# A change to a kernel

A Trainium2 kernel in Tile for eight cores. Each change is traced through the code before it is run; then its result is given, and at the end why.

## The inputs

From the reference program:

~~~python
D_MODEL = 1024
BATCH = 1
SEQ = 1024
DEPTH = 1
D_MIX = D_MODEL
CONV_GROUPS = 4
CONV_WIDTH = D_MIX // 4
CONV_K = 3
SB_HEADS = 6
SB_HEAD_DIM = 64
SB_WIDTH = SB_HEADS * SB_HEAD_DIM
SB_BLOCK = 128
GLA_HEADS = 4
GLA_WIDTH = D_MIX - CONV_WIDTH - SB_WIDTH
GLA_DV = GLA_WIDTH // GLA_HEADS
GLA_DK = GLA_DV // 2
GLA_KEY_WIDTH = GLA_HEADS * GLA_DK
GLA_GATE_RANK = 16
GLA_GATE_NORM = 16.0
GLA_CHUNK = 64
PROJ_SIZES = (CONV_WIDTH, CONV_WIDTH, CONV_WIDTH,
              SB_WIDTH, SB_WIDTH, SB_WIDTH,
              GLA_KEY_WIDTH, GLA_KEY_WIDTH, GLA_WIDTH, GLA_WIDTH, GLA_GATE_RANK)
D_PROJ = 3 * CONV_WIDTH + 3 * SB_WIDTH + 2 * GLA_KEY_WIDTH + 2 * GLA_WIDTH + GLA_GATE_RANK
N_EXPERTS = 16
N_GROUPS = 4
EXPERTS_PER_GROUP = N_EXPERTS // N_GROUPS
TOP_K = 2
D_EXPERT = 512
ALPHA = (2 * DEPTH) ** 0.25
BETA = (8 * DEPTH) ** -0.25
LN_EPS = 1e-5
RMS_EPS = 1e-6
kernel_name = "hybrid_conv_sb_gla_grouped_moe_deepnorm"
_drawn_inputs = setup_float32
def setup_float32(seed: int = 0) -> dict:
    key = jax.random.key(0)
    ks = jax.random.split(key, 20)
    f32 = jnp.float32
    nrm = lambda k, shape, s: jax.random.normal(k, shape, f32) * s
    x = nrm(ks[0], (BATCH, SEQ, D_MODEL), 1.0)
    w_in = nrm(ks[1], (DEPTH, D_MODEL, D_PROJ), D_MODEL ** -0.5)
    conv_w = nrm(ks[2], (DEPTH, CONV_K, CONV_WIDTH), CONV_K ** -0.5)
    conv_b = nrm(ks[3], (DEPTH, CONV_WIDTH), 0.01)
    gla_w_gate2 = nrm(ks[4], (DEPTH, GLA_GATE_RANK, GLA_KEY_WIDTH), GLA_GATE_RANK ** -0.5)
    gla_b_gate = nrm(ks[5], (DEPTH, GLA_KEY_WIDTH), 0.01)
    gla_norm_w = 1.0 + nrm(ks[6], (DEPTH, GLA_DV), 0.01)
    w_out = nrm(ks[7], (DEPTH, D_MIX, D_MODEL), D_MIX ** -0.5 * BETA)
    ln1_g = 1.0 + nrm(ks[8], (DEPTH, D_MODEL), 0.01)
    ln1_b = nrm(ks[9], (DEPTH, D_MODEL), 0.01)
    router_w = nrm(ks[10], (D_MODEL, N_EXPERTS), D_MODEL ** -0.5)
    router_bias = nrm(ks[11], (N_EXPERTS,), 0.01)
    w1 = nrm(ks[12], (DEPTH, N_EXPERTS, D_MODEL, D_EXPERT), D_MODEL ** -0.5)
    w3 = nrm(ks[13], (DEPTH, N_EXPERTS, D_MODEL, D_EXPERT), D_MODEL ** -0.5)
    w2 = nrm(ks[14], (DEPTH, N_EXPERTS, D_EXPERT, D_MODEL), D_EXPERT ** -0.5 * BETA)
    ln2_g = 1.0 + nrm(ks[15], (DEPTH, D_MODEL), 0.01)
    ln2_b = nrm(ks[16], (DEPTH, D_MODEL), 0.01)
    return {"x": x, "w_in": w_in, "conv_w": conv_w, "conv_b": conv_b,
            "gla_w_gate2": gla_w_gate2, "gla_b_gate": gla_b_gate, "gla_norm_w": gla_norm_w,
            "w_out": w_out, "ln1_g": ln1_g, "ln1_b": ln1_b,
            "router_w": router_w, "router_bias": router_bias,
            "w1": w1, "w3": w3, "w2": w2, "ln2_g": ln2_g, "ln2_b": ln2_b}
def setup_float32(seed=0):
    import zlib
    import numpy as np
    out = dict(_drawn_inputs(seed))
    spreads = {}
    factors = {'conv_b': 6.544, 'gla_b_gate': 7.431, 'gla_norm_w': 5.377, 'ln2_g': 5.728, 'ln2_b': 5.715}
    for name, (base, spread) in spreads.items():
        noise = np.random.default_rng([zlib.crc32(name.encode()), seed]).standard_normal(out[name].shape)
        drawn = base * np.exp(spread * noise) if base else spread * noise
        out[name] = __import__('jax').numpy.asarray(drawn.astype(out[name].dtype))
    for name, factor in factors.items():
        out[name] = (out[name] * factor).astype(out[name].dtype)
    return out
def setup_inputs():
    return {k: jnp.asarray(v).astype(jnp.bfloat16) for k, v in setup_float32(0).items()}
~~~

## The kernel

This version passes the check below. Parts that the changes do not touch are left out, as marked.

~~~python
import math
import numpy as np
import ml_dtypes
import concourse.bass as bass
from concourse import mybir
from concourse.libnrt import PhysicalAddress, get_dma_mask_from_physical
from concourse.replica_groups import logical_to_physical_core_id
bf = mybir.dt.bfloat16
f32 = mybir.dt.float32
u32 = mybir.dt.uint32
ALU = mybir.AluOpType
ACT = mybir.ActivationFunctionType
AX = mybir.AxisListType
RG = [list(range(8))]
ALPHA = 2 ** 0.25
CAP = 160
TAIL = CAP - 128
LIM = CAP
SPL = 704
PIECES = [(0, slice(0, 256)), (0, slice(256, 512)), (1, slice(0, 320)), (1, slice(320, 512))]
def input_shard_spec():
    return {}
def _const_table():
# ... lines 24 to 27 left out
    def add(name, a):
        cols[name] = (sum(x.shape[1] for x in parts), a.shape[1])
        parts.append(a.astype(np.float32))
    add("lneg", -(p >= f).astype(np.float32))
    add("oneneg", -np.ones((128, 128)))
    add("rst8", np.broadcast_to(np.tile((np.arange(8) > 0), 2)[None], (128, 16)))
    add("ones", np.ones((128, 128)))
    add("mgla", ((p <= f) & (p // 64 == f // 64)))
    add("slots", np.broadcast_to(np.arange(CAP)[None], (128, CAP)))
    idx = np.zeros((128, 8, 3))
    idx[:, :, 0] = np.arange(128)[:, None]
    idx[:, :, 1] = 128 * np.arange(8)[None]
    idx[:, :, 2] = 1
    add("idx", idx.reshape(128, 24))
    comb = np.zeros((128, 3))
    comb[0:2, 0:2] = 1
    comb[2, 1] = -4096
    comb[3:5, 2] = 1
    add("comb", comb)
    tie = -1e-37 * (np.arange(4)[None, :] < np.arange(4)[:, None]).astype(np.float32)
    add("tie", np.broadcast_to(np.tile(tie.reshape(1, 16), (1, 4)), (128, 64)))
    tbl = np.concatenate(parts, 1)
    return tbl.astype(ml_dtypes.bfloat16), cols
def _diag_table():
    p = np.arange(128)[:, None, None]
    r = np.arange(8)[None, :, None]
    i = np.arange(16)[None, None, :]
    return (p < 8 * i + r).astype(np.float32).astype(ml_dtypes.bfloat16)
def kernel(tc, ins, outs):
    nc = tc.nc
    V, S, P, T, SY = nc.vector, nc.scalar, nc.gpsimd, nc.tensor, nc.sync
# ... lines 59 to 70 left out
    dr = es.enter_context(tc.tile_pool(name="dr", bufs=1, space=bass.MemoryType.DRAM))
    def t(shape, dt, name, **k):
        return sb.tile(shape, dt, name=name, tag=k.pop("tag", name), **k)
    def pt(name, shape=(128, 512), dt=f32, tag="ps", bufs=7):
        return ps.tile(list(shape), dt, name=name, tag=tag, bufs=bufs)
    ET = mybir.EngineType
# ... lines 77 to 84 left out
    SY.dma_start(out=xb[:], in_=x[bass.ds(128 * pid, 128), :])
    ident = idt[:]
    def C(name):
        o, n = ccol[name]
        return ct[:, o:o + n]
# ... lines 90 to 98 left out
    def wl(eng, dst, start, n):
        eng.dma_start(out=dst, in_=w_in[:, :, bass.ds(start, n)])
# ... lines 101 to 110 left out
    SY.dma_start(out=prb[0:32, 2:5], in_=ins["conv_w"][0][:, bass.ds(32 * pid, 32)].rearrange("j p -> p j"),
                 allow_slow_non_contiguous=True)
    SY.dma_start(out=prb[0:32, 5:6], in_=ins["conv_b"][0:1, bass.ds(32 * pid, 32)].rearrange("o p -> p o"))
    for q in range(0, 8, 4):
# ... lines 115 to 127 left out
    def after(ap, j):
        SY.dma_start(out=gate_t[:, 8 * j:8 * j + 8], in_=ap)
    wz = t([128, 512], bf, "wz")
    V.memset(wz[:], 0.0)
    def warm(n, w=512, tag="ps", bufs=7):
        pp = pt("warm", tag=tag, bufs=bufs)
        for j in range(n):
            T.matmul(pp[:, 0:w], lhsT=wz[:, 0:128], rhs=wz[:, 0:w], start=True, stop=True)
    warm(7)
    xbT = t([128, 8, 128], bf, "xbT", tag="sc")
# ... lines 138 to 143 left out
    def own_T(src, dst, name):
        pp = pt(name, (128, 8, 128), bf)
        for k in range(8):
            T.transpose(pp[:, k, :], src[:, 128 * k:128 * k + 128], ident)
        S.copy(out=dst[:, 0:4, :], in_=pp[:, 0:4, :])
        V.tensor_copy(out=dst[:, 4:8, :], in_=pp[:, 4:8, :])
    def own(c, xt_):
        pp = pt(f"own{c}", (128, 3, 128))
        for k in range(8):
            for j in range(3):
                T.matmul(pp[:, j, :], lhsT=wkq[:, c, k, 128 * j:128 * j + 128], rhs=xt_[:, k, :],
                         start=(k == 0 and j == 0), stop=(k == 7), skip_group_check=True)
        return pp
    own_T(xb, xbT, "xbp")
    warm(1)
    pk = own(0, xbT)
    V.tensor_copy(out=kT[:], in_=pk[:])
    pgl = pt("pgl")
    for k in range(8):
        T.matmul(pgl[0:16, 0:128], lhsT=wgl[:, k, :], rhs=xbT[:, k, :], start=(k == 0), stop=(k == 7))
    S.copy(out=gl[:], in_=pgl[0:16, 0:128])
    warm(2)
    own_T(xo, xoT, "xop")
    warm(1)
    pq = own(1, xoT)
    V.tensor_scalar_mul(out=qA[:], in0=pq[:], scalar1=0.125)
    warm(1)
    def proj_half(wt, m, name, hf):
        pp = pt(f"{name}{hf}")
        for k in range(8):
            T.matmul(pp[0:m, :].rearrange("p (b i) -> p b i", b=4), lhsT=wt[:, k, 0:m], rhs=xT[:, k // 4, 4 * hf:4 * hf + 4, k % 4, :],
                     start=(k == 0), stop=(k == 7))
        return pp
    def proj_pair(wt, m, name):
        pps = [pt(f"{name}{hf}") for hf in range(2)]
        for kh in range(2):
            for hf in range(2):
                for k in range(4 * kh, 4 * kh + 4):
                    T.matmul(pps[hf][0:m, :].rearrange("p (b i) -> p b i", b=4), lhsT=wt[:, k, 0:m], rhs=xT[:, kh, 4 * hf:4 * hf + 4, k % 4, :],
                             start=(k == 0), stop=(k == 7))
        return pps
# ... lines 185 to 204 left out
    def values_proj(b):
        pp = pt(f"pV{b}", (128, 2, 192))
        for bb in range(2):
            for k in range(8):
                T.matmul(pp[:, bb, :], lhsT=xT[:, k // 4, b + bb, k % 4, :], rhs=wV[:, k, :],
                         start=(bb == 0 and k == 0), stop=(k == 7), skip_group_check=True)
        return pp
    def values_out(b, pp):
        if b in (2, 4):
            S.copy(out=vall[:, b:b + 2, :], in_=pp[:])
        else:
            V.tensor_copy(out=vall[:, b:b + 2, :], in_=pp[:])
    def zmm(dsts, kb, n):
        for j in range(3):
            for g in range(2):
                T.matmul(dsts[g][:, j, :], lhsT=kA[64 * g:64 * g + 64, kb, j, :],
                         rhs=qA[64 * g:64 * g + 64, j, 128 - n:128], start=(j == 0), stop=False, skip_group_check=True)
    sp = [[None] * 8 for _ in range(2)]
    Q = [[None] * 8 for _ in range(2)]
# ... lines 224 to 233 left out
        V.tensor_tensor(out=sv[:, :, 0:16], in0=sv[:, :, 0:16], in1=dmask[:].to_broadcast((128, 6, 16)), op=ALU.mult)
# ... lines 235 to 245 left out
    e1 = ExitStack()
    cc = e1.enter_context(tc.collective(replica_groups=RG, shared_outs=[glA[:], kA[:], xT[:, 0], xT[:, 1], vA[:]], sems=5))
    n_ = cc.remote_dma_broadcast_einops(kA[:].rearrange("p r j i -> p r (j i)"), kT[:].rearrange("p j i -> p (j i)"), remote_sem=cc.sems[0],
                                        repeat="R p f -> S p R f")
    cc.wait_inc(cc.sems[0], n_, acquire=[kA[:]])
    n_ = cc.remote_dma_broadcast_einops(glA[:], gl[:], remote_sem=cc.sems[1], repeat="R p f -> S p R f")
    cc.wait_inc(cc.sems[1], n_, acquire=[glA[:]])
    P.tensor_copy(out=prm[:], in_=prb[:])
    P.tensor_scalar_mul(out=prm[:, 0:1], in0=prm[:, 0:1], scalar1=-1.0)
    for j in range(3):
        P.tensor_scalar_mul(out=dw[:, j, :], in0=ident[0:32, 0:32], scalar1=prm[0:32, 2 + j:3 + j])
    for hf in range(2):
        n_ = cc.remote_dma_broadcast_einops(xT[:, hf].rearrange("p r k i -> p r (k i)"), xbT[:, 4 * hf:4 * hf + 4, :].rearrange("p k i -> p (k i)"),
                                            remote_sem=cc.sems[2 + hf], repeat="R p f -> S p R f")
        cc.wait_inc(cc.sems[2 + hf], n_, acquire=[xT[:, hf]])
    zstep(7)
    for hf in range(2):
        pp = pt(f"pg{hf}")
        T.matmul(pp[0:48, :], lhsT=wg2[:], rhs=glA[:, 4 * hf:4 * hf + 4, :].rearrange("p b i -> p (b i)"),
                 start=True, stop=True)
        S.activation(out=spg[:, 512 * hf:512 * hf + 512], in_=pp[0:48, :], func=ACT.Softplus, scale=-1.0, bias=prm[0:48, 0:1])
    V.tensor_tensor_scan(out=bc[:], data0=rst[:].rearrange("p c j -> p (c j)"), data1=spg[:], initial=0.0, op0=ALU.mult, op1=ALU.add)
    for kb in (6, 5, 4, 3, 2, 1, 0):
        zstep(kb)
# ... lines 270 to 274 left out
    S.activation(out=E_m[:], in_=bc[:], func=ACT.Exp, scale=1.0 / 16)
    S.activation(out=E_p[:], in_=bc[:], func=ACT.Exp, scale=-1.0 / 16)
    dec = t([112, 16], f32, "dec")
    P.tensor_copy(out=dec[0:48, :], in_=E_p[:].rearrange("p (c j) -> p c j", j=64)[:, :, 63])
    P.tensor_copy(out=dec[64:112, :], in_=E_p[:].rearrange("p (c j) -> p c j", j=64)[:, :, 63])
    gc = proj_pair(wC, 112, "pC")
    w_out = ins["w_out"][0]
    wo1 = t([128, 3, 1024], bf, "wo1")
    wo2 = t([128, 5, 1024], bf, "wo2")
    rwb = t([128, 8, 16], bf, "rwb")
    gbT = t([128, 2, 8], bf, "gbT")
    rbb = t([128, 16], bf, "rbb")
    lnp = t([128, 4, 1024], bf, "lnp")
    lnames = ("ln1_g", "ln1_b", "ln2_g", "ln2_b")
    w1 = t([128, 2, 8, 512], bf, "w1")
    w3 = t([128, 2, 8, 512], bf, "w3")
    w2 = t([128, 2, 4, 1024], bf, "w2")
    wdst = {"w1": w1, "w3": w3, "w2": w2}
    def wload(e, name, part=None):
        sv = ins[name][0][bass.ds(pid + 8 * e, 1)].rearrange("o (k p) f -> p (o k) f", p=128)
        kk = sv.shape[1]
        for q in range(0, kk, kk // 2) if part is None else [part * (kk // 2)]:
            SY.dma_start(out=wdst[name][:, e, q:q + kk // 2, :], in_=sv[:, q:q + kk // 2, :])
    def lnload(j):
        SY.dma_start(out=lnp[:, j, :], in_=ins[lnames[j]][0:1, :].to_broadcast((128, 1024)))
    after(kA[0:1, 0, 0, 0:8], 0)
    SY.dma_start(out=rwb[:], in_=ins["router_w"].rearrange("(k p) e -> p k e", p=128))
    for j, nm in enumerate(("ln1_g", "ln1_b")):
        SY.dma_start(out=gbT[:, j, :], in_=ins[nm][0:1, :].rearrange("o (k p) -> p (o k)", p=128), allow_slow_non_contiguous=True)
    SY.dma_start(out=rbb[:], in_=ins["router_bias"][None, :].to_broadcast((128, 16)))
    SY.dma_start(out=wo1[:], in_=w_out[256:640, :].rearrange("(k p) d -> p k d", p=128))
    for j in range(5):
        src = w_out[640:1024, :].rearrange("(R j d) c -> j R d c", j=3, d=16)[j] if j < 3 else \
            w_out[0:256, :].rearrange("(R j d) c -> j R d c", j=2, d=16)[j - 3]
        SY.dma_start(out=wo2[:, j, :], in_=src)
    lnload(0)
    lnload(1)
    qi = t([112, 1024], bf, "qi")
    ki = t([48, 1024], bf, "ki")
    ke = t([48, 16, 64], bf, "ke")
    keT = t([128, 8, 48], bf, "keT")
    sc = t([128, 8, 128], bf, "sc")
    kvS = t([112, 48, 16], f32, "kvS", tag="f2")
    st = t([112, 48, 16], bf, "st")
    dec0 = t([112, 48, 16], f32, "dec0", tag="f5")
    P.memset(dec0[:, :, 0:1], 0.0)
    P.memset(dec0[32:64, :, 1:16], 0.0)
    for o in (0, 64):
        P.tensor_copy(out=dec0[o:o + 48, :, 1:16], in_=dec[o:o + 48, 1:16].unsqueeze(1).to_broadcast((48, 48, 15)))
    P.memset(kvS[32:64, :, :], 0.0)
    ilT = t([5, 384], bf, "ilT")
    P.memset(ilT[:], 0.0)
    def g_ki(hf, pp):
        sl = slice(512 * hf, 512 * hf + 512)
        V.tensor_tensor(out=ki[:, sl], in0=pp[64:112, :], in1=E_m[:, sl], op=ALU.mult)
        V.tensor_tensor(out=ke[:, 8 * hf:8 * hf + 8, :], in0=ki[:, sl].rearrange("p (c j) -> p c j", j=64),
                        in1=dec[0:48, 8 * hf:8 * hf + 8].unsqueeze(2).to_broadcast((48, 8, 64)), op=ALU.mult)
    def g_qi(hf, pp):
        sl = slice(512 * hf, 512 * hf + 512)
        V.scalar_tensor_tensor(out=qi[0:48, sl], in0=pp[0:48, :], scalar=48 ** -0.5, in1=E_p[:, sl], op0=ALU.mult, op1=ALU.mult)
    def g_keT(hf):
        pp = pt(f"keTp{hf}", (128, 4, 48), bf)
        for b in range(4):
            c = 8 * hf + 2 * b
            T.transpose(pp[:, b, :], ke[:, c:c + 2, :].rearrange("p c j -> p (c j)"), ident[0:48, 0:48])
        V.tensor_copy(out=keT[:, 4 * hf:4 * hf + 4, :], in_=pp[:])
    def g_scores_mm(b4):
        pp = pt(f"sc{b4}", (128, 4, 128))
        for bb in range(4):
            sl = slice(128 * (4 * b4 + bb), 128 * (4 * b4 + bb) + 128)
            T.matmul(pp[:, bb, :], lhsT=ki[:, sl], rhs=qi[0:48, sl], start=True, stop=True, skip_group_check=True)
        return pp
    def g_scores_out(b4, pp):
        V.scalar_tensor_tensor(out=sc[:, 4 * b4:4 * b4 + 4, :], in0=pp[:], scalar=3e38,
                               in1=C("mgla").unsqueeze(1).to_broadcast((128, 4, 128)), op0=ALU.min, op1=ALU.mult)
    def g_qi2():
        P.tensor_copy(out=qi[64:112, :], in_=qi[0:48, :])
    def g_kv(c8):
        pp = [pt(f"kv{c8}{par}", (128, 4, 96)) for par in range(2)]
        for c in range(8 * c8, 8 * c8 + 8):
            o = 64 * (c % 2)
            T.matmul(pp[c % 2][0:48, (c % 8) // 2, :], lhsT=keT[o:o + 64, c // 2, :], rhs=vG[o:o + 64, c // 2, :], start=True, stop=True,
                     skip_group_check=True)
        for par in range(2):
            for half in range(2):
                (V.tensor_copy if par else S.copy)(out=kvS[64 * half:64 * half + 48, :, 8 * c8 + par:8 * c8 + 8:2].rearrange("p e c -> p c e"),
                       in_=pp[par][0:48, :, 48 * half:48 * half + 48])
    def g_chain():
        V.tensor_tensor_scan(out=st[:].rearrange("p e c -> p (e c)"), data0=dec0[:].rearrange("p e c -> p (e c)"),
                             data1=kvS[:].rearrange("p e c -> p (e c)"), initial=0.0, op0=ALU.mult, op1=ALU.add)
    ms = t([128, 8], f32, "ms")
    o2 = t([128, 8, 96], f32, "o2", tag="f2")
    yg0 = t([128, 8, 48], f32, "yg0")
    yg = t([128, 8, 48], bf, "yg")
    ymg = t([48, 8, 128], bf, "ymg", tag="rst")
    def g_og():
        pps = [pt(f"og{half}", (128, 8, 48)) for half in range(2)]
        for half in range(2):
            for b in range(8):
                T.matmul(pps[half][:, b, :], lhsT=sc[:, b, :], rhs=vG[:, b, 48 * half:48 * half + 48], start=(b == 0), stop=False,
                         skip_group_check=True)
        for c in range(1, 16):
            o = 64 * (c % 2)
            for half in range(2):
                ph = slice(64 * half, 64 * half + 48)
                T.matmul(pps[half][o:o + 64, c // 2, :], lhsT=qi[ph, 64 * c:64 * c + 64], rhs=st[ph, :, c - 1],
                         start=False, stop=(c >= 14), skip_group_check=True)
        return pps
    def g_norm(pp):
        for half in (1, 0):
            S.activation(out=o2[:, :, 48 * half:48 * half + 48], in_=pp[half][:], func=ACT.Square)
        V.tensor_reduce(out=ms[:], in_=o2[:], axis=AX.X, op=ALU.add)
        V.tensor_tensor(out=yg0[:], in0=pp[0][:], in1=sg[:], op=ALU.mult)
        S.activation(out=ms[:], in_=ms[:], func=ACT.Ln, scale=1.0 / 96, bias=eps6[:, 0:1])
        S.activation(out=ms[:], in_=ms[:], func=ACT.Exp, scale=-0.5)
    def g_scale(hf):
        hs = slice(4 * hf, 4 * hf + 4)
        V.tensor_tensor(out=yg[:, hs, :], in0=yg0[:, hs, :], in1=ms[:, hs].unsqueeze(2).to_broadcast((128, 4, 48)), op=ALU.mult)
    def g_fin(hf):
        pp = pt(f"ygT{hf}", (48, 4, 128), bf)
        for bb in range(4):
            T.transpose(pp[:, bb, :], yg[:, 4 * hf + bb, :], ident)
        src = pp[:].rearrange("p b (i r) -> p r (b i)", r=8)
        (S.copy if hf else V.tensor_copy)(out=ymg[:, :, 64 * hf:64 * hf + 64], in_=src)
    hb = t([64, 1024], f32, "hb", tag="f0")
    u = t([32, 1026], bf, "u")
# ... lines 401 to 403 left out
    def c_in(hf, pp):
        sl = slice(512 * hf, 512 * hf + 512)
        S.copy(out=hb[:, sl], in_=pp[0:64, :])
        V.tensor_tensor(out=u[:, 2 + 512 * hf:514 + 512 * hf], in0=pp[64:96, :], in1=hb[0:32, sl], op=ALU.mult)
    def c_taps(hf):
        pp = pt(f"cv{hf}")
        for j in range(3):
            T.matmul(pp[0:32, :], lhsT=dw[:, j, :], rhs=u[:, 2 - j + 512 * hf:514 - j + 512 * hf], start=(j == 0), stop=(j == 2))
        return pp
    def c_out(hf, pp):
        V.scalar_tensor_tensor(out=ymc[:, :, 64 * hf:64 * hf + 64].rearrange("p r i -> p i r"), in0=pp[0:32, :].rearrange("p (i r) -> p i r", r=8),
                               scalar=prm[0:32, 5:6], in1=hb[32:64, 512 * hf:512 * hf + 512].rearrange("p (i r) -> p i r", r=8),
                               op0=ALU.add, op1=ALU.mult)
    po = ps.tile([128, 3, 128], f32, name="po", tag="po", bufs=1)
    aT = {}
    def weights(kb):
        n = 128 - 16 * kb
        wps = [pt(f"w{g}{kb}", (128, 3, n)) for g in range(2)]
        zmm(wps, kb, n)
        for g in range(2):
            T.matmul(wps[g][:], lhsT=C("lneg"), rhs=sp[g][kb], start=False, stop=(kb == 7), skip_group_check=True)
            if kb < 7:
                T.matmul(wps[g][:, :, 16:n], lhsT=C("oneneg"), rhs=Q[g][kb], start=False, stop=True, skip_group_check=True)
            a_ = sb.tile([128, 3, n], bf, name=f"aT{g}{kb}", tag=f"aT{g}", bufs=5)
            S.activation(out=a_[:], in_=wps[g][:], func=ACT.Exp)
            aT[g, kb] = a_
    def amask(kb):
        for g in range(2):
            a_ = aT[g, kb]
            V.scalar_tensor_tensor(out=a_[:, :, 0:16], in0=a_[:, :, 0:16], scalar=2.0, in1=dmask[:].to_broadcast((128, 3, 16)),
                                   op0=ALU.min, op1=ALU.mult)
    def values(kb):
        n = 128 - 16 * kb
        for j in range(3):
            for g in range(2):
                hh = 2 * j + g
                T.matmul(po[64 * g:64 * g + 64, j, 128 - n:128],
                         lhsT=vA[:, kb, :, :].rearrange("p r c -> p (r c)")[:, 64 * hh:64 * hh + 64], rhs=aT[g, kb][:, j, :],
                         start=(kb == 0 and j == 0), stop=(kb == 7), skip_group_check=True)
    def ke_all():
        g_ki(0, gc[0])
        g_ki(1, gc[1])
# ... lines 446 to 450 left out
        P.tensor_tensor(out=gw[:, j], in0=rwb[:], in1=gbT[:, j, :].unsqueeze(2).to_broadcast((128, 8, 16)), op=ALU.mult)
    idf = t([128, 128], f32, "idf")
    P.tensor_copy(out=idf[:], in_=ident)
    onf = t([128, 128], f32, "onf")
    P.memset(onf[:], 1.0)
# ... lines 456 to 458 left out
    V.tensor_reduce(out=gws[:], in_=gw[:].rearrange("p j k e -> p j e k"), axis=AX.X, op=ALU.add)
# ... lines 460 to 465 left out
    cs = pt("cs")
    T.matmul(cs[:, 0:32], lhsT=onf[:], rhs=gws[:].rearrange("p j e -> p (j e)"), start=True, stop=True)
    g_qi2()
    ir = t([128, 2, 8, 5], bf, "ir")
    for e in range(2):
        P.tensor_copy(out=ir[:, e, :, 0:3], in_=C("idx").rearrange("p (r c) -> p r c", c=3))
    amask(0)
    amask(1)
# ... lines 474 to 476 left out
    values_out(6, values_proj(6))
    n_ = cc.remote_dma_broadcast_einops(vA[:], vall[:, :, 0:48], remote_sem=cc.sems[4], repeat="R p t c -> S p t R c")
    cc.wait_inc(cc.sems[4], n_, acquire=[vA[:]])
    e1.close()
    after(vA[0:1, 0, 0, 0:8], 5)
    wload(0, "w1")
    wload(0, "w3")
    P.tensor_scalar_max(out=th[:], in0=vall[:, :, 144:192], scalar1=-43.0)
    P.tensor_copy(out=nw[:], in_=nwb[:])
    P.tensor_tensor(out=sg[:], in0=vall[:, :, 144:192], in1=nw[:].unsqueeze(1).to_broadcast((128, 8, 48)), op=ALU.mult)
    g_kv(0)
    g_kv(1)
    S.activation(out=th[:], in_=th[:], func=ACT.Exp, scale=-1.0)
    S.activation(out=th[:], in_=th[:], func=ACT.Ln, bias=eps6[:, 2:3])
    S.activation(out=th[:], in_=th[:], func=ACT.Exp, scale=-1.0)
    P.tensor_tensor(out=sg[:], in0=sg[:], in1=th[:], op=ALU.mult)
    g_chain()
    css = t([128, 32], f32, "css")
    V.tensor_copy(out=css[:], in_=cs[:, 0:32])
    gwc = t([128, 8, 16], f32, "gwc")
    V.scalar_tensor_tensor(out=gwc[:], in0=css[:, 0:16].unsqueeze(1).to_broadcast((128, 8, 16)), scalar=-1.0 / 1024, in1=gw[:, 0], op0=ALU.mult, op1=ALU.add)
    gwh = t([128, 8, 2, 16], bf, "gwh")
    V.tensor_copy(out=gwh[:, :, 0, :], in_=gwc[:])
    V.tensor_tensor(out=gwh[:, :, 1, :], in0=gwc[:], in1=gwh[:, :, 0, :], op=ALU.subtract)
# ... lines 501 to 521 left out
    amask(4)
    with tc.collective(replica_groups=RG, shared_outs=[ya[:]], sems=2) as cc:
        a = cc.remote_dma_broadcast_einops(ya[:, 3:5, :], ymc[:], remote_sem=cc.sems[0], rearrange="R (j d) S f -> S (R d) j f", sizes={"d": 16})
        b_ = cc.remote_dma_broadcast_einops(ya[:, 0:3, :], ymg[:], remote_sem=cc.sems[1], rearrange="R (j d) S f -> S (R d) j f", sizes={"d": 16})
        cc.wait_inc(cc.sems[0], a, acquire=[ya[:, 3:5, :]])
        cc.wait_inc(cc.sems[1], b_, acquire=[ya[:, 0:3, :]])
    weights(5)
    values(3)
# ... lines 530 to 540 left out
    V.tensor_copy(out=ys[:], in_=po[:])
# ... lines 542 to 549 left out
    for hf in range(2):
        sl = slice(512 * hf, 512 * hf + 512)
        for k in (3, 4, 0, 1, 2):
            T.matmul(mix[hf][:], lhsT=ya[:, k, :], rhs=wo2[:, k, sl], start=(k == 3), stop=False)
        for k in range(3):
            T.matmul(mix[hf][:], lhsT=ys[:, k, :], rhs=wo1[:, k, sl], start=False, stop=(k == 2))
        V.scalar_tensor_tensor(out=x1[:, sl], in0=xo[:, sl], scalar=ALPHA, in1=mix[hf][:], op0=ALU.mult, op1=ALU.add)
        V.bn_stats(out=stats[:, hf, :], in_=x1[:, sl])
    def rstd_of(mvt, rstd, st_):
        V.bn_aggr(out=mvt[:], in_=st_[:].rearrange("p a s -> p (a s)"))
        rstd_act(mvt, rstd)
    def rstd_act(mvt, rstd):
        S.activation(out=rstd[:], in_=mvt[:, 1:2], func=ACT.Ln, bias=eps6[:, 1:2])
        S.activation(out=rstd[:], in_=rstd[:], func=ACT.Exp, scale=-0.5)
    def ln_half(src, mvt, rstd, g, b, dst, sl):
        V.scalar_tensor_tensor(out=src[:, sl], in0=src[:, sl], scalar=mvt[:, 0:1], in1=lnp[:, g, sl], op0=ALU.subtract, op1=ALU.mult)
        V.scalar_tensor_tensor(out=dst[:, sl], in0=src[:, sl], scalar=rstd[:, 0:1], in1=lnp[:, b, sl], op0=ALU.mult, op1=ALU.add)
    rstd1 = t([128, 1], f32, "rstd1")
    nmr = t([128, 1], f32, "nmr")
# ... lines 569 to 571 left out
        pp = pt(f"x1T{hf}", (128, 4, 128))
# ... lines 573 to 576 left out
    for hf in range(2):
        ks = slice(4 * hf, 4 * hf + 4)
        S.copy(out=tT[:, 0, ks, :], in_=tps[hf][:])
        if hf == 0:
            V.bn_aggr(out=mv[:], in_=stats[:].rearrange("p a s -> p (a s)"))
        else:
            rstd_act(mv, rstd1)
        V.tensor_tensor(out=tT[:, 1, ks, :], in0=tps[hf][:], in1=tT[:, 0, ks, :], op=ALU.subtract)
    pl = pt("pl")
    n_ = 0
    for k in range(8):
        for (a_, b_) in ((0, 0), (0, 1), (1, 0)):
            T.matmul(pl[:, 0:16], lhsT=tT[:, a_, k, :], rhs=gwh[:, k, b_, :], start=(n_ == 0), stop=(n_ == 23))
            n_ += 1
    warm(18)
    x1b = t([128, 1024], bf, "x1b", tag="f5")
    xn = t([128, 1024], bf, "xn", tag="ymc")
    V.scalar_tensor_tensor(out=nmr[:], in0=mv[:, 0:1], scalar=-1.0, in1=rstd1[:], op0=ALU.mult, op1=ALU.mult)
    S.activation(out=xn[:, SPL:1024], in_=x1[:, SPL:1024], func=ACT.Identity, scale=rstd1[:, 0:1], bias=nmr[:, 0:1])
    P.tensor_tensor(out=x1b[:, SPL:1024], in0=xn[:, SPL:1024], in1=lnp[:, 0, SPL:1024], op=ALU.mult)
    P.tensor_tensor(out=x1b[:, SPL:1024], in0=x1b[:, SPL:1024], in1=lnp[:, 1, SPL:1024], op=ALU.add)
    lg = t([128, 16], f32, "lg")
    V.scalar_tensor_tensor(out=lg[:], in0=pl[:, 0:16], scalar=rstd1[:, 0:1], in1=css[:, 16:32], op0=ALU.mult, op1=ALU.add)
    score = t([128, 16], f32, "score")
    S.activation(out=score[:], in_=lg[:], func=ACT.Exp, scale=-1.0)
    S.activation(out=xn[:, 0:SPL], in_=x1[:, 0:SPL], func=ACT.Identity, scale=rstd1[:, 0:1], bias=nmr[:, 0:1])
    x1d = dr.tile([8, 128, 1024], bf, name="x1d")
    V.tensor_scalar_add(out=score[:], in0=score[:], scalar1=1.0)
    V.reciprocal(out=score[:], in_=score[:])
    sel = t([128, 4, 4], f32, "sel")
    V.tensor_tensor(out=sel[:].rearrange("p g e -> p (g e)"), in0=score[:], in1=rbb[:], op=ALU.add)
    tie = C("tie").rearrange("p (g i j) -> p g i j", g=4, i=4)
    def rank(src, n, name):
        gt = t([128, n, 4, 4], f32, name + "gt")
        rk = t([128, n, 4], f32, name + "rk")
        si = src.unsqueeze(3).to_broadcast((128, n, 4, 4))
        sj = src.unsqueeze(2).to_broadcast((128, n, 4, 4))
        V.tensor_tensor(out=gt[:], in0=sj, in1=si, op=ALU.subtract)
        V.tensor_tensor(out=gt[:], in0=gt[:], in1=tie[:, 0:n], op=ALU.is_gt)
        V.tensor_reduce(out=rk[:], in_=gt[:], axis=AX.X, op=ALU.add)
        return rk
    rk = rank(sel[:], 4, "re")
    top = t([128, 4, 4], f32, "top")
    tsel = t([128, 4, 4], f32, "tsel")
    V.scalar_tensor_tensor(out=tsel[:], in0=rk[:], scalar=1.5, in1=sel[:], op0=ALU.is_lt, op1=ALU.mult)
    gs = t([128, 1, 4], f32, "gs")
    V.tensor_reduce(out=gs[:].rearrange("p o g -> p (o g)"), in_=tsel[:], axis=AX.X, op=ALU.add)
    V.tensor_scalar(out=top[:], in0=rk[:], scalar1=1.5, scalar2=None, op0=ALU.is_lt)
    rg = rank(gs[:], 1, "rg")
    V.scalar_tensor_tensor(out=top[:], in0=rg[:].rearrange("p o g -> p (o g)").unsqueeze(2).to_broadcast((128, 4, 4)), scalar=0.5, in1=top[:],
                           op0=ALU.is_lt, op1=ALU.mult)
    gate = t([128, 16], f32, "gate")
    gsum = t([128, 1], f32, "gsum")
    V.scalar_tensor_tensor(out=gate[:], in0=top[:].rearrange("p g e -> p (g e)"), scalar=1.0, in1=score[:], op0=ALU.mult, op1=ALU.mult,
                           accum_out=gsum[:])
    V.reciprocal(out=gsum[:], in_=gsum[:])
    gsnd = t([128, 8, 2, 2], f32, "gsnd")
    V.tensor_scalar_mul(out=gsnd[:, :, :, 0].rearrange("p s e -> p e s"), in0=gate[:].rearrange("p (e s) -> p e s", e=2), scalar1=gsum[:, 0:1])
    V.tensor_copy(out=gsnd[:, :, :, 1].rearrange("p s e -> p e s"), in_=top[:].rearrange("p g e -> p (g e)").rearrange("p (e s) -> p e s", e=2))
    ga_ = t([128, 8, 4], f32, "ga_")
    with tc.collective(replica_groups=RG, shared_outs=[ga_[:], x1d[:]], sems=2) as cc:
        a1 = cc.remote_dma_broadcast_einops(x1d[:][:, :, SPL:1024], x1b[:, SPL:1024], remote_sem=cc.sems[1], repeat="R p f -> S R p f")
        a = cc.remote_dma_broadcast_einops(ga_[:], gsnd[:].rearrange("p s e c -> p s (e c)"), remote_sem=cc.sems[0], rearrange="R p S c -> S p R c")
        cc.wait_inc(cc.sems[0], a, acquire=[ga_[:]])
        V.tensor_tensor(out=x1b[:, 0:SPL], in0=xn[:, 0:SPL], in1=lnp[:, 0, 0:SPL], op=ALU.mult)
        V.tensor_tensor(out=x1b[:, 0:SPL], in0=x1b[:, 0:SPL], in1=lnp[:, 1, 0:SPL], op=ALU.add)
        a2 = cc.remote_dma_broadcast_einops(x1d[:][:, :, 0:SPL], x1b[:, 0:SPL], remote_sem=cc.sems[1], repeat="R p f -> S R p f")
        cc.wait_inc(cc.sems[1], a1 + a2, acquire=[x1d[:]])
    G = ga_[:].rearrange("p r (e c) -> p e r c", e=2)
    mk = t([128, 2, 8], bf, "mk")
    V.tensor_copy(out=mk[:], in_=G[:, :, :, 1])
    ydr = [dr.tile([1024, 512], bf, name=f"ydr{hf}") for hf in range(2)]
    inc = t([128, 2, 8], bf, "inc")
    V.tensor_tensor_scan(out=inc[:].rearrange("p e r -> p (e r)"), data0=C("rst8"), data1=mk[:].rearrange("p e r -> p (e r)"), initial=0.0,
                         op0=ALU.mult, op1=ALU.add)
    nmk = t([128, 16], bf, "nmk")
    V.tensor_scalar(out=nmk[:], in0=mk[:].rearrange("p e r -> p (e r)"), scalar1=-4096.0, scalar2=4096.0, op0=ALU.mult, op1=ALU.add)
    pp = pt("pos")
    T.matmul(pp[:, 0:16], lhsT=C("lneg"), rhs=mk[:].rearrange("p e r -> p (e r)"), start=True, stop=False)
    T.matmul(pp[:, 0:16], lhsT=C("ones"), rhs=inc[:].rearrange("p e r -> p (e r)"), start=False, stop=False)
    T.matmul(pp[:, 0:16], lhsT=ident, rhs=nmk[:], start=False, stop=True)
    V.tensor_copy(out=ir[:, :, :, 3], in_=G[:, :, :, 0])
    V.tensor_tensor(out=ir[:, :, :, 4], in0=G[:, :, :, 0], in1=ir[:, :, :, 3], op=ALU.subtract)
    pC_ = pt("cnt")
    T.matmul(pC_[0:1, 0:16], lhsT=C("ones")[:, 0:1], rhs=inc[:].rearrange("p e r -> p (e r)"), start=True, stop=True)
    pos = t([128, 16], f32, "pos")
    V.tensor_copy(out=pos[:], in_=pp[:, 0:16])
    pA_ = pt("il", (128, 2, CAP))
    warm(1)
    oh = t([128, 2, 8, CAP], bf, "oh", tag="vA")
    oha = t([128, 2, CAP], f32, "oha", tag="f6")
    owner = "VVVVSVPVVVPVSVVP"
    pairs = [(e, r) for e in range(2) for r in range(8)]
    na = 0
    for (e, r), w_ in zip(pairs, owner):
        if w_ == "S":
            S.activation(out=oha[:, na, :], in_=C("slots")[:, 0:CAP], func=ACT.Abs, scale=-1.0, bias=pos[:, 8 * e + r:8 * e + r + 1])
            S.activation(out=oh[:, e, r, :], in_=oha[:, na, :], func=ACT.Relu, scale=-1.0, bias=eps6[:, 2:3])
            na += 1
        else:
            (P if w_ == "P" else V).tensor_scalar(
                out=oh[:, e, r, :], in0=C("slots")[:, 0:CAP], scalar1=pos[:, 8 * e + r:8 * e + r + 1], scalar2=None, op0=ALU.is_equal)
    for n_, (e, r) in enumerate(pairs):
        T.matmul(pA_[0:5, e, :], lhsT=ir[:, e, r, :], rhs=oh[:, e, r, :], start=(n_ == 0), stop=(r == 7), skip_group_check=True)
    pI_ = pt("ilt", (128, 4, 8))
    V.tensor_copy(out=ilT[:, 0:256].rearrange("p (e s) -> p e s", e=2), in_=pA_[0:5, :, 0:128])
    S.copy(out=ilT[:, 256:256 + 2 * TAIL].rearrange("p (e s) -> p e s", e=2), in_=pA_[0:5, :, 128:CAP])
    warm(1)
    for j in range(3):
        T.matmul(pI_[:, j, 0:3], lhsT=ilT[:, 128 * j:128 * j + 128], rhs=C("comb")[0:5, :], start=(j == 0), stop=True, skip_group_check=True)
    def lists(src, n, sfx):
        gts = t([128, n], f32, "gts" + sfx)
        gi = t([128, n], u32, "gi" + sfx)
        il = t([128, n, 5], f32, "il" + sfx)
        V.tensor_copy(out=il[:], in_=src[:, :, 0:5])
        V.tensor_tensor(out=gi[:], in0=il[:, :, 0], in1=il[:, :, 1], op=ALU.add)
        rowf = t([128, n], f32, "rowf" + sfx)
        V.scalar_tensor_tensor(out=rowf[:], in0=il[:, :, 2], scalar=-4096.0, in1=il[:, :, 0], op0=ALU.mult, op1=ALU.add)
        si = t([128, n], u32, "si" + sfx)
        V.scalar_tensor_tensor(out=si[:], in0=rowf[:], scalar=4096.0, in1=il[:, :, 1], op0=ALU.add, op1=ALU.add)
        V.tensor_tensor(out=gts[:], in0=il[:, :, 3], in1=il[:, :, 4], op=ALU.add)
        return gi, si, gts
    gi = t([128, 3], u32, "gi")
    si = t([128, 3], u32, "si")
    gts = t([128, 3], f32, "gts")
    V.tensor_copy(out=gi[:], in_=pI_[:, 0:3, 0])
    V.tensor_scalar_add(out=si[:], in0=pI_[:, 0:3, 1], scalar1=4096.0)
    V.tensor_copy(out=gts[:], in_=pI_[:, 0:3, 2])
    thr = t([1, 8], f32, "thr")
    nr = t([1, 1], u32, "nr")
    nrf = t([1, 1], f32, "nrf")
    mxc = t([1, 1], f32, "mxc")
    V.tensor_reduce(out=mxc[:], in_=pC_[0:1, 0:16], axis=AX.X, op=ALU.max)
    V.tensor_scalar(out=thr[:], in0=C("idx")[0:1, :].rearrange("p (r c) -> p r c", c=3)[:, :, 1], scalar1=float(LIM), scalar2=mxc[:, 0:1],
                    op0=ALU.add, op1=ALU.is_lt)
    V.tensor_reduce(out=nrf[:], in_=thr[:], axis=AX.X, op=ALU.add)
    V.tensor_copy(out=nr[:], in_=nrf[:])
    warm(14)
    posr = t([128, 16], f32, "posr")
    V.tensor_scalar_add(out=posr[:], in0=pos[:], scalar1=-float(LIM))
    V.scalar_tensor_tensor(out=x1[:], in0=x1[:], scalar=mv[:, 0:1], in1=lnp[:, 0, :], op0=ALU.subtract, op1=ALU.mult)
    x1rows = x1d[:].rearrange("r p f -> (r p) f")
    S.preload_act_table_set("silu_and_others")
    xeT = t([128, 2, 8, CAP], bf, "xeT", tag="wo1")
    xes = {}
    for j in (0, 2, 1):
        xe = t([128, 1024], bf, f"xe{j}", tag=("wV", "kT", "sc")[j])
        m = 128 if j < 2 else 2 * TAIL
        P.indirect_dma_start(out=xe[0:m, :], out_offset=None, in_=x1rows,
                             in_offset=bass.IndirectOffsetOnAxis(ap=gi[0:m, j:j + 1], axis=0))
        xes[j] = xe
    zt = t([128, 1024], bf, "zt")
    P.memset(zt[:], 0.0)
    fin = t([128, 8, 1024], bf, "fin", tag="big0")
    P.memset(fin[:], 0.0)
# ... lines 732 to 738 left out
    def dispatch(j):
        m = 128 if j < 2 else 2 * TAIL
        pps = [pt(f"xeT{j}{i}", (128, 4, 128), bf) for i in range(2)]
        for k in range(8):
            T.transpose(pps[k // 4][:, k % 4, 0:m], xes[j][0:m, 128 * k:128 * k + 128], ident[0:m, 0:m])
        for i, copy in enumerate((V.tensor_copy, S.copy)):
            if j < 2:
                copy(out=xeT[:, j, 4 * i:4 * i + 4, 0:128], in_=pps[i][:])
            else:
                copy(out=xeT[:, :, 4 * i:4 * i + 4, 128:CAP], in_=pps[i][:, :, 0:m].rearrange("p k (e s) -> p e k s", e=2))
    hT = t([128, 2, 4, CAP], bf, "hT", tag="vall")
    def hidden(e, f):
        p1 = pt(f"h1{e}{f}")
        p3 = pt(f"h3{e}{f}")
        for k in range(8):
            T.matmul(p1[:, 0:CAP], lhsT=w1[:, e, k, 128 * f:128 * f + 128], rhs=xeT[:, e, k, :], start=(k == 0), stop=(k == 7))
        for k in range(8):
            T.matmul(p3[:, 0:CAP], lhsT=w3[:, e, k, 128 * f:128 * f + 128], rhs=xeT[:, e, k, :], start=(k == 0), stop=(k == 7))
        si_ = sb.tile([128, CAP], f32, name=f"sl{e}{f}", tag="sl", bufs=2)
        S.activation(out=si_[:], in_=p1[:, 0:CAP], func=ACT.Silu)
        V.tensor_tensor(out=hT[:, e, f, :], in0=si_[:], in1=p3[:, 0:CAP], op=ALU.mult)
    ovf = t([128, 8192], bf, "ovf", tag="big1")
    xeT2 = ovf[:, 0:2048].rearrange("p (e k s) -> p e k s", e=2, k=8)
# ... lines 762 to 767 left out
    def more():
        pp = pt("ilr", (128, 2, 5))
        for e in range(2):
            for r in range(8):
                V.tensor_scalar(out=oh[:, e, r, 0:128], in0=C("slots")[:, 0:128], scalar1=posr[:, 8 * e + r:8 * e + r + 1], scalar2=None,
                                op0=ALU.is_equal)
                T.matmul(pp[:, e, :], lhsT=oh[:, e, r, 0:128], rhs=ir[:, e, r, :], start=(e == 0 and r == 0), stop=(r == 7), skip_group_check=True)
        gi2, si2, gts2 = lists(pp[:], 2, "r")
        V.tensor_scalar_add(out=posr[:], in0=posr[:], scalar1=-128.0)
        for e in range(2):
# ... lines 778 to 780 left out
            for k in range(8):
                T.transpose(pp[:, k, :], xe2[:, e, 128 * k:128 * k + 128], ident)
            V.tensor_copy(out=xeT2[:, e], in_=pp[:])
            p1 = pt("h1r")
# ... lines 785 to 791 left out
            for f in range(4):
                T.transpose(pp[:, f, :], h2[:, 128 * f:128 * f + 128], ident)
            V.tensor_copy(out=hT2[:, e], in_=pp[:])
            for hf in range(2):
                sl = slice(512 * hf, 512 * hf + 512)
                pp = pt("yr")
                for f in range(4):
                    T.matmul(pp[:], lhsT=hT2[:, e, f, :], rhs=w2[:, e, f, sl], start=(f == 0), stop=(f == 3))
                V.tensor_scalar_mul(out=ye2[:, e, sl], in0=pp[:], scalar1=gts2[:, e:e + 1])
                P.indirect_dma_start(out=ydr[hf][:], out_offset=bass.IndirectOffsetOnAxis(ap=si2[:, e:e + 1], axis=0),
                                     in_=ye2[:, e, sl], in_offset=None, bounds_check=1023, oob_is_err=False)
    with tc.If(nrv > 0):
        with tc.For_i(0, nrv, 1):
# ... lines 805 to 809 left out
    for f in range(1, 4):
        hidden(0, f)
    V.scalar_tensor_tensor(out=x1[:], in0=x1[:], scalar=rstd1[:, 0:1], in1=lnp[:, 1, :], op0=ALU.mult, op1=ALU.add)
    for f in range(4):
        hidden(1, f)
# ... lines 815 to 819 left out
    def expert_out(j, hf):
        m = 128 if j < 2 else 2 * TAIL
        pp = pt(f"y{j}{hf}")
        sl = slice(512 * hf, 512 * hf + 512)
        for f in range(4):
            if j < 2:
                T.matmul(pp[:], lhsT=hT[:, j, f, 0:128], rhs=w2[:, j, f, sl], start=(f == 0), stop=(f == 3))
            else:
                for e in range(2):
                    T.matmul(pp[TAIL * e:TAIL * e + TAIL, :], lhsT=hT[:, e, f, 128:CAP], rhs=w2[:, e, f, sl], start=(f == 0), stop=(f == 3),
                             skip_group_check=True)
        if (j + hf) % 2:
            S.activation(out=ye[j][0:m, sl], in_=pp[0:m, :], func=ACT.Copy, scale=gts[0:m, j:j + 1])
        else:
            V.tensor_scalar_mul(out=ye[j][0:m, sl], in0=pp[0:m, :], scalar1=gts[0:m, j:j + 1])
    def scatter(j, hf):
        m = 128 if j < 2 else 2 * TAIL
        i = P.indirect_dma_start(out=ydr[hf][:], out_offset=bass.IndirectOffsetOnAxis(ap=si[0:m, j:j + 1], axis=0),
                                 in_=ye[j][0:m, 512 * hf:512 * hf + 512], in_offset=None, bounds_check=1023, oob_is_err=False)
        i = getattr(i, "ins", i)
        for (o, h2) in scat:
            if h2 == hf:
                tc.declare_no_dep(i, o, reason="the rows of different slots are distinct")
        scat.append((i, hf))
    x2 = t([128, 1024], f32, "x2", tag="f0")
    with tc.collective(replica_groups=RG, shared_outs=[yin[0], yin[1]], sems=4) as cc:
        def send(q, after_=None):
            hf, cs_ = PIECES[q]
            a = cc.remote_dma_broadcast_einops(yin[hf][:, :, cs_], ydr[hf][:, cs_], remote_sem=cc.sems[q], rearrange="R (S p) f -> S p R f")
            if after_ is not None:
                tc.add_manual_dep(cc.last_trigger.ins, after_.name,
                                  mybir.DependencyInfo(mybir.DependencyClass.Sync, mybir.DependencyReason.DATA),
                                  reason="the descriptors of the last scatter go first")
            cc.wait_inc(cc.sems[q], a, acquire=[yin[hf][:, :, cs_]])
        for hf in range(2):
            for j in (2, 0, 1):
# ... lines 856 to 870 left out
    for q in range(4):
        hf, cs_ = PIECES[q]
        sl = slice(512 * hf + cs_.start, 512 * hf + cs_.stop)
        n = cs_.stop - cs_.start
        pp = pt(f"cmb{q}")
        for r in range(8):
            T.matmul(pp[:, 0:n], lhsT=ident, rhs=yin[hf][:, r, cs_], start=(r == 0), stop=(r == 7))
        V.scalar_tensor_tensor(out=x2[:, sl], in0=x1[:, sl], scalar=ALPHA, in1=pp[:, 0:n], op0=ALU.mult, op1=ALU.add)
        V.bn_stats(out=stats2[:, q, :], in_=x2[:, sl])
# ... lines 880 to 882 left out
    rstd_of(mv2, rstd2, stats2)
    quarters = [slice(256 * q, 256 * q + 256) for q in range(4)]
    with tc.collective(replica_groups=RG, shared_outs=[fin[:]], sems=4) as cc:
        for sl in quarters:
            ln_half(x2, mv2, rstd2, 2, 3, ob, sl)
        for arm in tc.SwitchCoreId([ET.Pool], n=128):
# ... lines 889 to 892 left out
            if rank == 0:
                cc.wait_entry_barrier(synchronizes=[fin[:]])
                for q, sl in enumerate(quarters):
                    cc.wait_inc(cc.sems[q], sum(m.bit_count() for m in masks[1:]), acquire=[fin[:, :, sl]])
            else:
                for q, sl in enumerate(quarters):
                    cc.remote_dma(fin[:, rank, sl], ob[:, sl], remote_sem=cc.sems[q], pid=root.pnc, routing_id=root.rid,
                                  dma_engine_mask=masks[rank])
    ov = out.rearrange("(i r) d -> i r d", r=8)
    SY.dma_start(out=ov[:, 0, 0:512], in_=ob[:, 0:512])
    for q, sl in enumerate(quarters):
# ... lines 904 to 908 left out
~~~

## The check

Each version is built for the chip and then run in the instruction-level simulator with its race detector on. The run must end, and the outputs must be finite and agree with the reference within bounds. A version can fail by a data race, a semaphore race, a deadlock, NaN or inf, wrong values, a read of memory that it has not written, or a refusal by the build. The simulator fills memory that was never written with NaN and refuses most reads of bytes that still belong to an earlier tile. Tile gives a tile its slot at its first write; tiles of one tag take their slots in the order in which the code first writes them, while other ready work may be reordered; a deadlock over slots is found when the kernel is built. The race detector takes semaphore waits and drains, with what follows from them, as order. Queue order serves between TensorE's matmuls and transposes, except in the row-tile case below; on another engine it does not order a compute instruction's write after an earlier compute instruction's read, whatever the distance. It also counts as data races, when nothing orders them, two engines on one PSUM bank and 32-partition quadrant, reads included; two matmuls from different row tiles of one tiling mode into one bank and quadrant; and two Pool instructions in which different Q7 cores both read or both write the same 16 partitions, the cores being counted from each operand's start partition. A wait on an engine's compute instruction covers its earlier compute instructions. Most reads of SBUF or PSUM bytes last written under another tensor's name are refused, padding included.

## Change 1, to the kernel above

~~~diff
--- before.py
+++ after.py
@@ -322,7 +322,7 @@
     for o in (0, 64):
         P.tensor_copy(out=dec0[o:o + 48, :, 1:16], in_=dec[o:o + 48, 1:16].unsqueeze(1).to_broadcast((48, 48, 15)))
     P.memset(kvS[32:64, :, :], 0.0)
-    ilT = t([5, 384], bf, "ilT")
+    ilT = t([5, 2, CAP], bf, "ilT")
     P.memset(ilT[:], 0.0)
     def g_ki(hf, pp):
         sl = slice(512 * hf, 512 * hf + 512)
@@ -626,42 +626,43 @@
     V.scalar_tensor_tensor(out=top[:], in0=rg[:].rearrange("p o g -> p (o g)").unsqueeze(2).to_broadcast((128, 4, 4)), scalar=0.5, in1=top[:],
                            op0=ALU.is_lt, op1=ALU.mult)
     gate = t([128, 16], f32, "gate")
+    gsnd = t([128, 8, 2, 2], f32, "gsnd")
     gsum = t([128, 1], f32, "gsum")
     V.scalar_tensor_tensor(out=gate[:], in0=top[:].rearrange("p g e -> p (g e)"), scalar=1.0, in1=score[:], op0=ALU.mult, op1=ALU.mult,
                            accum_out=gsum[:])
+    V.tensor_copy(out=gsnd[:, :, :, 1].rearrange("p s e -> p e s"), in_=top[:].rearrange("p g e -> p (g e)").rearrange("p (e s) -> p e s", e=2))
     V.reciprocal(out=gsum[:], in_=gsum[:])
-    gsnd = t([128, 8, 2, 2], f32, "gsnd")
     V.tensor_scalar_mul(out=gsnd[:, :, :, 0].rearrange("p s e -> p e s"), in0=gate[:].rearrange("p (e s) -> p e s", e=2), scalar1=gsum[:, 0:1])
-    V.tensor_copy(out=gsnd[:, :, :, 1].rearrange("p s e -> p e s"), in_=top[:].rearrange("p g e -> p (g e)").rearrange("p (e s) -> p e s", e=2))
     ga_ = t([128, 8, 4], f32, "ga_")
     with tc.collective(replica_groups=RG, shared_outs=[ga_[:], x1d[:]], sems=2) as cc:
         a1 = cc.remote_dma_broadcast_einops(x1d[:][:, :, SPL:1024], x1b[:, SPL:1024], remote_sem=cc.sems[1], repeat="R p f -> S R p f")
+        P.tensor_tensor(out=x1b[:, 0:SPL], in0=xn[:, 0:SPL], in1=lnp[:, 0, 0:SPL], op=ALU.mult)
         a = cc.remote_dma_broadcast_einops(ga_[:], gsnd[:].rearrange("p s e c -> p s (e c)"), remote_sem=cc.sems[0], rearrange="R p S c -> S p R c")
         cc.wait_inc(cc.sems[0], a, acquire=[ga_[:]])
-        V.tensor_tensor(out=x1b[:, 0:SPL], in0=xn[:, 0:SPL], in1=lnp[:, 0, 0:SPL], op=ALU.mult)
-        V.tensor_tensor(out=x1b[:, 0:SPL], in0=x1b[:, 0:SPL], in1=lnp[:, 1, 0:SPL], op=ALU.add)
-        a2 = cc.remote_dma_broadcast_einops(x1d[:][:, :, 0:SPL], x1b[:, 0:SPL], remote_sem=cc.sems[1], repeat="R p f -> S R p f")
-        cc.wait_inc(cc.sems[1], a1 + a2, acquire=[x1d[:]])
+        for sl in (slice(0, SPL // 2), slice(SPL // 2, SPL)):
+            V.tensor_tensor(out=x1b[:, sl], in0=x1b[:, sl], in1=lnp[:, 1, sl], op=ALU.add)
+            a1 += cc.remote_dma_broadcast_einops(x1d[:][:, :, sl], x1b[:, sl], remote_sem=cc.sems[1], repeat="R p f -> S R p f")
+        cc.wait_inc(cc.sems[1], a1, acquire=[x1d[:]])
     G = ga_[:].rearrange("p r (e c) -> p e r c", e=2)
     mk = t([128, 2, 8], bf, "mk")
-    V.tensor_copy(out=mk[:], in_=G[:, :, :, 1])
     ydr = [dr.tile([1024, 512], bf, name=f"ydr{hf}") for hf in range(2)]
     inc = t([128, 2, 8], bf, "inc")
-    V.tensor_tensor_scan(out=inc[:].rearrange("p e r -> p (e r)"), data0=C("rst8"), data1=mk[:].rearrange("p e r -> p (e r)"), initial=0.0,
-                         op0=ALU.mult, op1=ALU.add)
-    nmk = t([128, 16], bf, "nmk")
-    V.tensor_scalar(out=nmk[:], in0=mk[:].rearrange("p e r -> p (e r)"), scalar1=-4096.0, scalar2=4096.0, op0=ALU.mult, op1=ALU.add)
+    for e in range(2):
+        V.tensor_tensor_scan(out=inc[:, e, :], data0=C("rst8")[:, 0:8], data1=G[:, e, :, 1], initial=0.0, op0=ALU.mult, op1=ALU.add)
+    V.tensor_copy(out=mk[:], in_=G[:, :, :, 1])
+    nmk = t([128, 2, 8], bf, "nmk")
+    V.tensor_scalar(out=nmk[:], in0=G[:, :, :, 1], scalar1=-4096.0, scalar2=4096.0, op0=ALU.mult, op1=ALU.add)
     pp = pt("pos")
-    T.matmul(pp[:, 0:16], lhsT=C("lneg"), rhs=mk[:].rearrange("p e r -> p (e r)"), start=True, stop=False)
-    T.matmul(pp[:, 0:16], lhsT=C("ones"), rhs=inc[:].rearrange("p e r -> p (e r)"), start=False, stop=False)
-    T.matmul(pp[:, 0:16], lhsT=ident, rhs=nmk[:], start=False, stop=True)
+    T.matmul(pp[:, 0:16], lhsT=C("ones"), rhs=inc[:].rearrange("p e r -> p (e r)"), start=True, stop=False)
+    T.matmul(pp[:, 0:16], lhsT=C("lneg"), rhs=mk[:].rearrange("p e r -> p (e r)"), start=False, stop=False)
+    T.matmul(pp[:, 0:16], lhsT=ident, rhs=nmk[:].rearrange("p e r -> p (e r)"), start=False, stop=True)
     V.tensor_copy(out=ir[:, :, :, 3], in_=G[:, :, :, 0])
     V.tensor_tensor(out=ir[:, :, :, 4], in0=G[:, :, :, 0], in1=ir[:, :, :, 3], op=ALU.subtract)
     pC_ = pt("cnt")
     T.matmul(pC_[0:1, 0:16], lhsT=C("ones")[:, 0:1], rhs=inc[:].rearrange("p e r -> p (e r)"), start=True, stop=True)
     pos = t([128, 16], f32, "pos")
     V.tensor_copy(out=pos[:], in_=pp[:, 0:16])
-    pA_ = pt("il", (128, 2, CAP))
+    pA_ = [pt(f"il{e}") for e in range(2)]
     warm(1)
     oh = t([128, 2, 8, CAP], bf, "oh", tag="vA")
     oha = t([128, 2, CAP], f32, "oha", tag="f6")
@@ -677,13 +678,16 @@
             (P if w_ == "P" else V).tensor_scalar(
                 out=oh[:, e, r, :], in0=C("slots")[:, 0:CAP], scalar1=pos[:, 8 * e + r:8 * e + r + 1], scalar2=None, op0=ALU.is_equal)
     for n_, (e, r) in enumerate(pairs):
-        T.matmul(pA_[0:5, e, :], lhsT=ir[:, e, r, :], rhs=oh[:, e, r, :], start=(n_ == 0), stop=(r == 7), skip_group_check=True)
+        T.matmul(pA_[e][0:5, 0:CAP], lhsT=ir[:, e, r, :], rhs=oh[:, e, r, :], start=(r == 0), stop=(r == 7))
     pI_ = pt("ilt", (128, 4, 8))
-    V.tensor_copy(out=ilT[:, 0:256].rearrange("p (e s) -> p e s", e=2), in_=pA_[0:5, :, 0:128])
-    S.copy(out=ilT[:, 256:256 + 2 * TAIL].rearrange("p (e s) -> p e s", e=2), in_=pA_[0:5, :, 128:CAP])
+    S.copy(out=ilT[:, 0, :], in_=pA_[0][0:5, 0:CAP])
+    V.tensor_copy(out=ilT[:, 1, :], in_=pA_[1][0:5, 0:CAP])
     warm(1)
-    for j in range(3):
-        T.matmul(pI_[:, j, 0:3], lhsT=ilT[:, 128 * j:128 * j + 128], rhs=C("comb")[0:5, :], start=(j == 0), stop=True, skip_group_check=True)
+    for e in range(2):
+        T.matmul(pI_[:, e, 0:3], lhsT=ilT[:, e, 0:128], rhs=C("comb")[0:5, :], start=(e == 0), stop=True, skip_group_check=True)
+    for e in range(2):
+        T.matmul(pI_[TAIL * e:TAIL * e + TAIL, 2, 0:3], lhsT=ilT[:, e, 128:CAP], rhs=C("comb")[0:5, :], start=False, stop=True, skip_group_check=True)
+    T.matmul(pI_[2 * TAIL:128, 2, 0:3], lhsT=ilT[:, 0, 2 * TAIL:128], rhs=C("comb")[0:5, :], start=False, stop=True, skip_group_check=True)
     def lists(src, n, sfx):
         gts = t([128, n], f32, "gts" + sfx)
         gi = t([128, n], u32, "gi" + sfx)
~~~

### Trace

1. The diff, hunk by hunk.
 - `ilT` goes from `[5, 384]` to `[5, 2, CAP]` (CAP = 160, so 320 columns); its Pool memset stays.
 - `gsnd` is declared earlier, and its mask copy moves before the reciprocal.
 - In the collective, the product on `x1b[:, 0:704]` moves from V to P, ahead of the `ga_` broadcast.
 - The add and its broadcast split into columns 0:352 and 352:704, all counted into `a1` on `cc.sems[1]`.
 - The scan into `inc` becomes one per `e`, read from `G`; `mk` is written after it; `nmk` becomes `[128, 2, 8]`, read from `G`.
 - The `pos` matmuls are reordered.
 - `pA_` becomes two PSUM tiles of tag "ps"; each has its own group.
 - `ilT` is filled by one S copy and one V copy; `pI_` gets five matmuls instead of three.

2. `gsnd`. Component 1 is written from `top`, final after its last `scalar_tensor_tensor`. Component 0 is written after `V.reciprocal`. Components cover all 8·2·2 values before `a` sends them. Is `gsum` still complete? Its writer, the `accum_out`, precedes the reciprocal, and the copy touches neither `gsum` nor `gate`. Same-engine read-after-write needs a wait, and Tile emits it from the tracked access. Closed.

3. `P.tensor_tensor(out=x1b[:, 0:SPL], in0=xn[:, 0:SPL], in1=lnp[:, 0, 0:SPL], ...)`. All operands are SBUF bf16 starting at partition 0, so Pool may take them; no PSUM is involved. `xn[:, 0:704]` is written by the S `Identity` activation, and `lnp[:, 0]` by `lnload(0)`. The broadcast of `x1b[:, 704:1024]` may still be reading; columns 0:704 do not overlap it. Each Q7 core owns its native 16 partitions in this and the neighbouring Pool operations, so no cross-core overlap arises.
 Could the Pool instruction block the broadcast of `gsnd` for ever? It needs the S activation, which needs `x1`, `rstd1` and `nmr`, none of which waits on this collective. A delay at most.

4. The split loop. Trip one: V adds `lnp[:, 1, 0:352]` in place on `x1b[:, 0:352]`, then broadcasts it to `x1d[:, :, 0:352]`. Trip two does 352:704. V's second add does not touch the bytes that the first broadcast reads. Each add needs P's product, a tracked cross-engine dependency on `x1b`.
 Together with 704:1024 the three broadcasts cover all 1024 columns of `x1d`. `cc.wait_inc(cc.sems[1], a1, acquire=[x1d[:]])` comes after both additions to `a1`, so the count is the sum of all three.
 Can the wait be met early by a different mix of increments? It is the only wait on `sems[1]`, and its value is the complete total; a part of the increments cannot reach it. `sems[0]` still counts `a` alone.
 The name `sl` is rebound here. The printed later uses assign it in their own loop or function first. Closed.

5. Scans. `C("rst8")[:, 0:8]` is 0,1,1,1,1,1,1,1. For `e` = 0, `data1` is `G[:, 0, :, 1]`, eight fp32 values of step 4 in `ga_`. First element: 0·0 + m0; middle r = 3: m0+…+m3; last r = 7: the row total. `e` = 1 begins again from `initial=0.0`, which is what the reset at position 8 did. Outputs are `inc[:, 0, :]` and `inc[:, 1, :]`, so all 16 are written.
 Is bf16 against fp32 input legal? The Vector engine computes in fp32 and, as the Trainium skill's VectorE page has it, integer operands are converted and scalars read at their own dtype; for two mixed streams in a scan it gives no prohibition. The printed code already mixes fp32 and bf16 in `V.scalar_tensor_tensor(out=lg...)`-style operations such as `in0=xo` bf16 with fp32 PSUM. A builder check on the scan's output dtype would meet bf16, the dtype of `inc` before as well. Values are at most 8, exact in bf16. A small residual doubt stays about the mixed scan.

6. `mk` and `nmk`. Both read `G[:, :, :, 1]`, acquired by the wait on `sems[0]`. `nmk` is 4096 − 4096·m, either 0 or 4096, exact in bf16. The flattening `"p e r -> p (e r)"` gives 16 columns in the same order as before.
 The `pos` sum is now ones·inc, then lneg·mk, then ident·nmk: `start=True` on the first, and the rest accumulate on the same bank, 128 partitions and 16 columns. Three commuting terms with integer values below 2^24, so the sum is the same.

7. `pA_`. Each tile is one bank; `pA_[e][0:5, 0:160]` uses 640 bytes. `e` = 0: r = 0 clears, r = 1..7 add, `stop` at 7; then `e` = 1 in the other bank. No group clears another's bits.
 Do seven slots suffice? Tag "ps" first writes run: pos, cnt, warm, il0, il1, warm, ilt, then warm(14). That is exactly seven through `ilt`; the eighth takes a slot freed by `pos`, whose reader is the copy into `pos`. Earlier slots such as `pl` are freed by `lg`, well before. `cnt` is freed by `mxc`, which reads only `cnt`. No cycle.

8. Copies. S reads il0 while V reads il1; the matmuls of `e` = 1 write il1 while S may read il0. Different banks, so no collision. Both write disjoint columns of `ilT`, 0:160 and 160:320, on partitions 0:5; the memset precedes both.

9. The `pI_` matmuls. The first (`e` = 0, `start=True`) has 128 stationary columns, so it clears the bits of the whole bank in all four quadrants; the PSUM page of the Trainium skill states the zero region that way. The second writes row j = 1, columns 8:11. Then for row j = 2, columns 16:19: `e` = 0 writes partitions 0:32, `e` = 1 writes 32:64, and the last writes 64:128 from `ilT[:, 0, 64:128]`, 64 columns.
 Each lands on clear bits, so `start=False` overwrites. Do bits leak between them? They are per quadrant and column; the three take quadrants 0, 1 and 2–3, disjoint.
 Output starts 0, 32, 64 with widths 32, 32, 64 are aligned column tiles. All contract over 5 rows starting at partition 0, so no two come from different row tiles; TensorE queue order then serves.

10. Readers of `pI_`. `V.tensor_copy(out=gi[:], in_=pI_[:, 0:3, 0])` reads all 128 partitions of row 2. The third matmul is what fills 64:128 there. Its values are entries of expert 0's slots 64..127: finite and non-negative in `gi`. Formerly those rows came from zeroed columns 320:384. Users of row 2 take `0:m` with m = 2·TAIL = 64 (`indirect_dma_start`, `expert_out`, `scatter`), so the changed filler is unused.
 Partition 32e+s holds slot 128+s of expert e, the same as the old `(e s)` packing, and `hT[:, e, f, 128:CAP]` goes to `TAIL * e`. Consistent.

11. Left-out lines: `_const_table`, `expert_out`'s surroundings, `more` and `zstep` in part. The printed part of `more` uses `ir`, `posr` and `oh`, not `ilT` or `pA_`.

12. Weighing. No fault follows from the printed lines. The riskiest new access is the read of `pI_[64:128, 2, :]`, closed by the fifth matmul with `lhsT=ilT[:, 0, 2 * TAIL:128]` over bits cleared by the first. The next is the mixed-dtype scan, which stays a slight build risk. A pass is expected.

Verdict before the run: it passes the check (chance of passing: 88 in 100).

### Result

The version passed the check.

## Why change 1 passed

A near version read memory that it had not written, or went out of bounds:

~~~text
concourse.bass_interp.WorkerFailure: Worker process crashed during simulation: 1 (exit code 1), 2 (exit code 1), 3 (exit code 1), 4 (exit code 1), 5 (exit code 1), 6 (exit code 1), 7 (exit code 1)
Worker 1 raised RuntimeError: Attempt to read data for psum tensor ilt_1172 (id: 85) accessed memory that's potentially conflicting with
- warm_1042 (line 75, id: 79)
(The other workers' errors are in this exception's `raised`, and on stderr.)
~~~

From that version to this one:

~~~diff
--- before.py
+++ after.py
@@ -688,4 +688,5 @@
     for e in range(2):
         T.matmul(pI_[TAIL * e:TAIL * e + TAIL, 2, 0:3], lhsT=ilT[:, e, 128:CAP], rhs=C("comb")[0:5, :], start=False, stop=True, skip_group_check=True)
+    T.matmul(pI_[2 * TAIL:128, 2, 0:3], lhsT=ilT[:, 0, 2 * TAIL:128], rhs=C("comb")[0:5, :], start=False, stop=True, skip_group_check=True)
     def lists(src, n, sfx):
         gts = t([128, n], f32, "gts" + sfx)
~~~

The easiest place to break was row 2 of `pI_`. The change replaces one 128-column product for that row by three, and the two of `TAIL` = 32 columns write only partitions 0:32 and 32:64. Yet `V.tensor_copy(out=gi[:], in_=pI_[:, 0:3, 0])` and the `si` and `gts` lines read all 128 partitions of rows 0 to 2.

The line that keeps it right is `T.matmul(pI_[2 * TAIL:128, 2, 0:3], lhsT=ilT[:, 0, 2 * TAIL:128], ...)`: 64 columns into partitions 64:128.

The near version differs only by lacking that line. Its message names a read of `ilt` that conflicts with a `warm` tile. Both carry tag "ps", and `warm` writes all 128 partitions and, by default, 512 columns of its bank. So the bytes at partitions 64:128 of row 2 were still last written under the name of `warm`: the one added line writes exactly there, and with it the refusal is gone. The message does not say which of the three reads met them. The rule comes from the check and the message: most reads of SBUF or PSUM bytes last written under another tensor's name are refused.

The kernel before the change was protected by `ilT` of 384 columns, whose third block of 128 gave row 2 a full product.

On a chip. No chip run of this version is shown, and a pass in the simulator leaves that open.

The trace in hindsight. The forecast was right. Steps 9 and 10 decided it: the five products fill rows 0 to 2 on all 128 partitions, and the readers take all of them. Step 7 counts the seven first writes from `pos` through `ilt` rightly and takes the earlier `pl` into account; that the eighth takes the slot freed by `pos` is assumed, since the printed code does not fix which freed slot is taken. Step 5 quotes "`in0=xo` bf16 with fp32 PSUM" for `lg`, but `lg` has `in0=pl[:, 0:16]`; `xo` belongs to the `x1` line. Its doubt about a scan with mixed dtypes is settled by the pass. Step 11 names left-out lines without resting on them.

To carry over. When one matmul into a PSUM tile is split into narrower ones, check that their output partitions together still cover everything a later copy reads, unused rows included.
